# A change to a kernel

A Trainium2 kernel in Tile. Each change is traced through the code before it is run; then its result is given, and at the end why.

## The inputs

From the reference program:

~~~python
D_MODEL = 1024
BATCH = 1
SEQ = 2048
DEPTH = 1
HEAD_DIM = 64
N_Q_HEADS = 8
N_KV_HEADS = 2
Q_PER_KV = N_Q_HEADS // N_KV_HEADS
ATTN_WIDTH = N_Q_HEADS * HEAD_DIM
KV_WIDTH = N_KV_HEADS * HEAD_DIM
WINDOW = 128
ATTN_BLOCK = 128
ROPE_THETA = 10000.0
SSM_HEADS = 8
SSM_HEAD_DIM = 64
SSM_WIDTH = SSM_HEADS * SSM_HEAD_DIM
SSM_GROUPS = 2
HEADS_PER_GROUP = SSM_HEADS // SSM_GROUPS
D_STATE = 128
CONV_WIDTH = 4
CHUNK = 128
CONV_CH = SSM_WIDTH + 2 * SSM_GROUPS * D_STATE
MIX_WIDTH = ATTN_WIDTH + SSM_WIDTH
IN_PROJ = ATTN_WIDTH + 2 * KV_WIDTH + SSM_WIDTH + CONV_CH + SSM_HEADS
D_FF = -(-8 * D_MODEL // (3 * 256)) * 256
N_MOD = 6
EPS = 1e-6
kernel_name = "hymba_swa_sink_ssd_adaln_layer"
~~~

The reference program's inputs, by name, type and shape:

~~~text
x: float32 [1, 2048, 1024]
c: float32 [1, 1024]
positions: int32 [1, 2048]
w_ada: float32 [1, 1024, 6144]
b_ada: float32 [1, 6144]
norm1_w: float32 [1, 1024]
w_in: float32 [1, 1024, 2312]
conv_w: float32 [1, 4, 1024]
conv_b: float32 [1, 1024]
dt_bias: float32 [1, 8]
a_log: float32 [1, 8]
d_skip: float32 [1, 8]
attn_sinks: float32 [1, 8]
ssm_norm_w: float32 [1, 512]
w_out: float32 [1, 1024, 1024]
norm2_w: float32 [1, 1024]
w_gate_up: float32 [1, 1024, 5632]
w_down: float32 [1, 2816, 1024]
final_norm_w: float32 [1024]
~~~

## The kernel

This version passes the check below. Parts that the changes do not touch are left out, as marked.

~~~python
import math
from contextlib import ExitStack
import numpy as np
import concourse.bass as bass
import concourse.tile as tile
from concourse import mybir
from concourse.masks import make_identity
from concourse._compat import with_exitstack
F32 = mybir.dt.float32
F32R = mybir.dt.float32r
I32 = mybir.dt.int32
AF = mybir.ActivationFunctionType
ALU = mybir.AluOpType
P = 128
S = 2048
D = 1024
KT = D // P
T = 512
NB = S // T
NT = T // P
FF = 2816
NF = FF // P
G = 4
# ... lines 24 to 30 stand in the diff
TWO_PI_1 = 6.25
TWO_PI_2 = float((np.float32(2 * math.pi - 6.25).view(np.int32) & np.int32(-4096)).view(np.float32))
# ... lines 33 to 36 left out
def hymba_layer(ctx, tc, xT, crow, pos, wada, vecs, rows, wq, wkv, wz, wx, wo, wgu, wd4, wd2, outT):
    nc = tc.nc
    cst = ctx.enter_context(tc.tile_pool(name="cst", bufs=1))
    wt = ctx.enter_context(tc.tile_pool(name="wt", bufs=1))
    fw = ctx.enter_context(tc.tile_pool(name="fw", bufs=1))
    mixing, projecting = ExitStack(), ExitStack()
    sb = mixing.enter_context(tc.tile_pool(name="mix", bufs=1, side="right"))
    xp = projecting.enter_context(tc.tile_pool(name="mxp", bufs=1))
    ip = projecting.enter_context(tc.tile_pool(name="inp", bufs=1))
    pp = ctx.enter_context(tc.tile_pool(name="pp", bufs=1, space=bass.MemoryType.PSUM))
    dr = ctx.enter_context(tc.tile_pool(name="dr", bufs=1, space=bass.MemoryType.DRAM))
    def big(tag, bufs, dt=F32, pool=sb):
        return pool.tile([P, T], dt, name=tag, tag=tag, bufs=bufs)
    def pair(tag, bufs, dt=F32R, pool=sb):
        two = pool.tile([P, 2, T], dt, name=tag, tag=tag, bufs=bufs)
        return two[:, 0, :], two[:, 1, :]
    def bank(tag, bufs):
        return pp.tile([P, T], F32, name=tag, tag=tag, bufs=bufs)
    def dense():
        return bank("d", 4)
    def side_bank(i):
# ... lines 58 to 63 stand in the diff
        def m1(self):
            return small([P, 2 * P], "m1", self.n1, pool=self.pool)
        def m2(self):
# ... lines 67 to 79 stand in the diff
    nc.sync.dma_start(row, rows.broadcast_to([P, 32]))
    posi = const([P, S // P], "posi", I32, pool=ip)
# ... lines 82 to 86 left out
    ident = const([P, P], "ident", pool=cst)
    make_identity(nc, ident)
    ones = const([P, P], "ones", pool=cst)
# ... lines 90 to 113 left out
    def silu_c(i):
        cs, th = csil[:, i * T:(i + 1) * T], big("s", 3, pool=fw)
        nc.scalar.activation(th, cs, AF.Tanh, scale=0.5)
        nc.vector.scalar_tensor_tensor(cs, th, 1.0, cs, ALU.add, ALU.mult)
    mod = const([P, 48], "mod", pool=cst)
    part = const([P, 48], "part", pool=ip)
    def ada(i, m):
        w = m().rearrange("p h t -> p (h t)").bitcast(F32)
        nc.sync.dma_start(w, wada[i])
        nc.vector.tensor_tensor_reduce(w, w, csil, 0.5, b_ada[:, i:i + 1], ALU.mult, ALU.add, mod[:, i:i + 1])
    def ada_later(i):
        halves = [slice(0, T), slice(T, D)]
# ... lines 126 to 132 stand in the diff
            nc.vector.tensor_tensor_reduce(w, w, csil[:, hs], 0.5, src, ALU.mult, ALU.add, dst)
        yield
    dsh = const([P, 4], "dsh", pool=cst)
    scl1 = const([P, 8], "scl1", pool=ip)
    scl2 = const([P, 8], "scl2", pool=cst)
    sh1, gate1, sh2, gate2 = (mod[:, i * 8:(i + 1) * 8] for i in (0, 2, 3, 5))
    cos = const([P, S // P, HALF], "cos", pool=ip)
    sin = const([P, S // P, HALF], "sin", pool=ip)
    def rope_tables():
        posf = const([P, S // P], "posf", pool=ip)
        nc.vector.tensor_copy(posf, posi)
        ang = big("s", 3, pool=fw)
# ... lines 145 to 151 stand in the diff
            nc.vector.tensor_scalar(k, k, ROUND, turn, ALU.subtract, ALU.subtract)
            nc.vector.scalar_tensor_tensor(r, k, -TWO_PI_1, ang, ALU.mult, ALU.add)
            nc.vector.scalar_tensor_tensor(r, k, -TWO_PI_2, r, ALU.mult, ALU.add)
# ... lines 155 to 160 stand in the diff
        nc.vector.tensor_scalar(a.bitcast(I32), ms.bitcast(I32), 1, None, ALU.logical_shift_right)
        nc.vector.tensor_scalar(y.bitcast(I32), a.bitcast(I32), -1.0, float(0x5F3759DF), ALU.mult, ALU.add)
        if eng is nc.gpsimd:
            eng.tensor_scalar(xh, ms, -0.5, 0.0, ALU.mult, ALU.add)
            for _ in range(3):
                eng.tensor_tensor(a, y, y, ALU.mult)
                eng.tensor_tensor(b, a, xh, ALU.mult)
                eng.tensor_scalar(a, b, 1.0, 1.5, ALU.mult, ALU.add)
                eng.tensor_tensor(y, a, y, ALU.mult)
            return
        for _ in range(3):
# ... lines 172 to 174 left out
    def split(x, into):
        hi, lo = into
        nc.scalar.activation(hi, x, AF.Copy)
        split.last = nc.vector.tensor_tensor(lo, x, hi.bitcast(F32), ALU.subtract)
        return hi, lo
    split_d = {}
    def weight(src, n, key, store):
        two = wt.tile([P, 2, 528], F32R, name="w", tag="w", bufs=SPLIT)
        hi, lo = two[:, 0, :n], two[:, 1, :n]
        if key in split_d:
            nc.sync.dma_start(two[:, :, :n].bitcast(F32), split_d[key])
            return hi, lo
        raw = wt.tile([P, 528], F32, name="raw", tag="raw", bufs=RAW)
        nc.sync.dma_start(raw[:, :n], src)
        nc.scalar.activation(hi, raw[:, :n], AF.Copy)
# ... lines 190 to 197 stand in the diff
        mm3.last = nc.tensor.matmul(out, alo, bhi, start=False, stop=last)
    def square_into(acc, x, first, eng=nc.gpsimd, tmp=tmp):
        if first:
            nc.scalar.activation(acc, x, AF.Square)
        else:
            sq = tmp()[:, 0:x.shape[1]]
            nc.scalar.activation(sq, x, AF.Square)
            eng.tensor_tensor(acc, acc, sq, ALU.add)
    def rstd(acc, eng=nc.vector, st=None):
# ... lines 207 to 212 stand in the diff
        y = small([P, NT], "rstd", 5, pool=cst)[:, 0:n]
        rsqrt(y, ms, n, eng)
        return y
    def spread(y, eng=nc.vector, bc=None):
        dg, n = tmp(), y.shape[1]
        for t in range(n):
            spread.last = eng.tensor_scalar(dg[:, t * P:(t + 1) * P], ident, y[:, t:t + 1], 0.0, ALU.mult, ALU.add)
        bc = (norm_bank() if bc is None else bc)[:, 0:n * P]
        nc.tensor.matmul(bc, ones, dg[:, 0:n * P], start=True, stop=True)
        return bc
    def modulated(x, bc, scale, shift, into):
        h = tmp()
# ... lines 225 to 231 stand in the diff
        load_x.last = nc.sync.dma_start(x, xT[b, d])
        return x
    def halved(two):
# ... lines 235 to 251 stand in the diff
    xs_d = [dr.tile([8, P, T], F32, name=f"xs{b}") for b in range(NB)]
    dt_of = {}
    def staged():
        return small([P, 256], "so", 4, pool=ip)
    def rope(dst, src, heads, gt):
        s4 = src.rearrange("p (h two j) -> p h two j", two=2, j=HALF)
        d4 = dst.rearrange("p (h two j) -> p h two j", two=2, j=HALF)
        tm = big("s", 3, pool=fw)[:, :heads * 64]
        t4 = tm.rearrange("p (h two j) -> p h two j", two=2, j=HALF)
        c = cos[:, gt, :].unsqueeze(1).broadcast_to([P, heads, HALF])
        s = sin[:, gt, :].unsqueeze(1).broadcast_to([P, heads, HALF])
        for i in range(2):
            nc.vector.tensor_tensor(d4[:, :, i, :], s4[:, :, i, :], c, ALU.mult)
# ... lines 265 to 276 stand in the diff
                    ts = slice(t * P, (t + 1) * P)
                    mm3(out, h[k][0][:, ts], h[k][1][:, ts], whi[:, cs], wlo[:, cs],
                        k == 0 and i % per == 0, k == KT - 1 and i % per == per - 1)
            if kp < KT // 2 - 1 and (per == 2 or kp % 2):
                yield
# ... lines 282 to 291 stand in the diff
                        ts = slice(t * P, (t + 1) * P)
                        for c in range(2):
                            cs = slice(e * 256, e * 256 + 256)
                            mm3(qb[t][:, c * 256:c * 256 + 256], h[k][0][:, ts], h[k][1][:, ts],
                                ws[c][0][:, cs], ws[c][1][:, cs], k == 0 and c == 0, k == KT - 1 and c == 1)
                yield
# ... lines 298 to 320 stand in the diff
            ps = dense()
# ... lines 322 to 328 stand in the diff
                    mm3(ps, whi[:, ws], wlo[:, ws], h[k][0], h[k][1], k == 0, k == KT - 1)
            cin = small([P, T + 3], "cin", 2, pool=ip)
            nc.gpsimd.tensor_copy(cin[:, 0:3], halo[:, c, :])
            nc.scalar.copy(cin[:, 3:T + 3], ps)
            nc.gpsimd.tensor_copy(halo[:, c, :], cin[:, T:T + 3])
            cv, th, o = big("s", 3, pool=fw), big("s", 3, pool=fw), big("sx", 2, pool=ip)
            nc.scalar.activation(cv, cin[:, 0:T], AF.Identity, scale=conv_w[:, c, 0:1], bias=conv_b[:, c:c + 1])
            nc.scalar.activation(th, cin[:, 1:1 + T], AF.Copy, scale=conv_w[:, c, 1:2])
            nc.vector.scalar_tensor_tensor(cv, ps, conv_w[:, c, 3:4], cv, ALU.mult, ALU.add)
            nc.vector.scalar_tensor_tensor(th, cin[:, 2:2 + T], conv_w[:, c, 2:3], th, ALU.mult, ALU.add)
# ... lines 339 to 353 stand in the diff
    carry = {"state": None}
    neg_a = const([P, 8], "neg_a")
    k_ring = const([P, 2, 2, 2, P], "k_ring", F32R)
    v_ring = const([P, 4 * 192 + 64], "v_ring", F32R)
    nc.gpsimd.memset(k_ring.bitcast(F32), 0.0)
    nc.gpsimd.memset(v_ring.bitcast(F32), 0.0)
    def steps(b):
        x32 = dt_of[b].rearrange("p t h -> p (t h)")
        scr = tmp()
        u, r, s2, po, av = (scr[:, i * NT * 8:(i + 1) * NT * 8] for i in range(5))
        dt, a = small([P, NT, 8], "dtv", 1), av.rearrange("p (t h) -> p t h", h=8)
        dtf, af = dt.rearrange("p t h -> p (t h)"), a.rearrange("p t h -> p (t h)")
        nc.vector.scalar_tensor_tensor(u, x32, -1.0, x32, ALU.mult, ALU.max)
        nc.scalar.activation(u, u, AF.Exp, scale=-1.0)
        nc.vector.tensor_scalar(r, u, 2.0, None, ALU.add)
        nc.vector.reciprocal(r, r)
        nc.vector.tensor_tensor(u, u, r, ALU.mult)
        nc.vector.tensor_tensor(s2, u, u, ALU.mult)
        nc.vector.tensor_scalar(po, s2, 1.0 / 17, None, ALU.mult)
        for n in (15, 13, 11, 9, 7, 5, 3):
            nc.vector.scalar_tensor_tensor(po, po, 1.0 / n, s2, ALU.add, ALU.mult)
        nc.vector.scalar_tensor_tensor(po, po, 1.0, u, ALU.add, ALU.mult)
        nc.vector.tensor_scalar(u, x32, 0.0, None, ALU.max)
        nc.vector.scalar_tensor_tensor(dtf, po, 2.0, u, ALU.mult, ALU.add)
        nc.vector.tensor_tensor(a, dt, neg_a.unsqueeze(1).broadcast_to([P, NT, 8]), ALU.mult)
        ahi = small([P, NT, 8], "ahi", 1, F32R)
        alo = small([P, NT, 8], "alo", 1)
        nc.vector.tensor_copy(ahi, a)
        nc.vector.tensor_tensor(alo, a, ahi.bitcast(F32), ALU.subtract)
        yield
        ps = bank("st", 1)
        nc.tensor.matmul(ps[:, 0:32], upper, af, start=True, stop=True)
        nc.tensor.matmul(ps[:, 32:64], later, af, start=True, stop=True)
        nc.tensor.matmul(ps[:, 64:96], ones, af, start=True, stop=True)
        ex = small([P, 3, NT, 8], "ex", 1)
        nc.scalar.activation(ex.rearrange("p k t h -> p (k t h)"), ps[:, 0:96], AF.Exp)
        return dt, ahi, alo, ex
# ... lines 391 to 394 left out
    def attentions(b, m):
        late = []
        def values_of(sms, slots, t):
            got = {}
            def turn(j):
                if j % 2 == 0:
                    got["pT"] = [m.m4().rearrange("p h t -> p (h t)").rearrange("p (b j k) -> p b j k", b=4, j=2)
                                 for _ in range(2)]
                transposed(sms[j], got["pT"], len(slots), j % 2)
            def sums(half):
                if half == 0:
# ... lines 406 to 420 stand in the diff
            nc.tensor.transpose(ps[:, 0:P], kv[:, 0:P], ident)
            for r in range(2):
                rs = slice(r * 64, (r + 1) * 64)
                nc.scalar.copy(k_ring[rs, 0, slot, r, :], ps[rs, 0:P])
                nc.vector.tensor_tensor(k_ring[rs, 1, slot, r, :], ps[rs, 0:P],
                                        k_ring[rs, 0, slot, r, :].bitcast(F32), ALU.subtract)
            ps = bank("at", 1)
# ... lines 428 to 432 left out
            nc.vector.scalar_tensor_tensor(qlo, ps, 0.125, qhi.bitcast(F32), ALU.mult, ALU.subtract)
            st = small([P, 4, 8], "ast", 1)
            yield
            sms = []
            for j in range(4):
                if held:
                    held[0](j)
# ... lines 440 to 445 stand in the diff
                    if j == 1:
                        yield
            load_values(kv, slot)
            if held:
                yield
            held = values_of(sms, slots, t)
        for j in range(4):
            held[0](j)
# ... lines 454 to 469 left out
        for i, slot in enumerate(slots):
# ... lines 471 to 493 left out
    def transposed(sm, pT, ns, at):
        ps = bank("at", 1)
# ... lines 496 to 498 left out
        ps = ps[:, :2 * P * ns].rearrange("p (b k) -> p b k", k=P)
        hi, lo = (pT[i][:, 0:2 * ns, at, :] for i in range(2))
        nc.scalar.activation(hi, ps, AF.Copy)
        nc.vector.tensor_tensor(lo, ps, hi.bitcast(F32), ALU.subtract)
    def values(out, pT, slots, half):
        po = bank("am", 1)[:, 0:2 * P]
        for s, slot in enumerate(slots):
            for r in range(2):
                b = 2 * s + r
                vhi, vlo = (v_ring[:, at:at + P] for at in (slot * 192 + r * 64, (2 + slot) * 192 + r * 64))
# ... lines 509 to 516 stand in the diff
            hs, u = slice(4 * g, 4 * g + 4), m.m4()
            uhi, ulo = u[:, 0, :], u[:, 1, :]
# ... lines 519 to 523 left out
        def decays(u, cbt):
            sg = bank("sm", 1)
            nc.tensor.matmul(sg, later_r, u[0], start=True, stop=False)
            nc.tensor.matmul(sg, later_r, u[1], start=False, stop=True)
            dm = m.m2()
# ... lines 529 to 532 left out
        def turned(y, o, ts):
            ps = bank("st", 1)
            for c in range(4):
                nc.tensor.transpose(ps[:, c * P:(c + 1) * P], y[:, c * P:(c + 1) * P], ident)
# ... lines 537 to 548 stand in the diff
            ps = bank("st", 1)
            for c in range(4):
                nc.tensor.transpose(ps[:, c * P:(c + 1) * P], x[c], ident)
            xdt, xsd, xdte = m.m2(), m.m2(), m.m2()
# ... lines 553 to 555 left out
            ps = bank("sm", 1)
# ... lines 557 to 575 left out
            if old is not None:
                y = m.m2()
                yo = bank("st", 1)
# ... lines 579 to 582 left out
                nc.gpsimd.tensor_tensor(y, y, xsd, ALU.add)
# ... lines 584 to 589 stand in the diff
                                 xdte[:, g * 256:(g + 1) * 256], start=True, stop=True)
            new = big("state", 2)
            if old is not None:
                nc.gpsimd.tensor_tensor(by_head(new), by_head(old), bc64(etot), ALU.mult)
                nc.vector.tensor_tensor(new, new, st, ALU.add)
            else:
                nc.vector.tensor_copy(new, st)
            carry["state"] = new
            yield
            yd = bank("sm", 1)
# ... lines 600 to 605 left out
            o = m.m2()
            for g in range(2):
# ... lines 608 to 613 stand in the diff
                gs = slice(g * 256, (g + 1) * 256)
                nc.scalar.activation(y[:, gs], y[:, gs], AF.Copy, scale=rs[:, g:g + 1])
            out = (y, o, ts)
            yield
# ... lines 618 to 655 stand in the diff
        flip[0] += 1
        eng = nc.vector if flip[0] % 2 else nc.gpsimd
        eng.tensor_tensor(lo, x, hi.bitcast(F32), ALU.subtract)
    def halves(x, eng):
        two = wt.tile([P, 2, 528], F32R, name="w", tag="w", bufs=SPLIT)
        hi, lo = two[:, 0, 0:T], two[:, 1, 0:T]
        nc.scalar.activation(hi, x, AF.Copy)
        eng.tensor_tensor(lo, x, hi.bitcast(F32), ALU.subtract)
        return hi, lo
    def load_w(src):
        raw = wt.tile([P, 528], F32, name="raw", tag="raw", bufs=RAW)[:, 0:T]
        nc.sync.dma_start(raw, src)
        return raw
    def operands(s, ops, bp, bc):
# ... lines 670 to 672 left out
        for k in range(4):
# ... lines 674 to 682 left out
            for name, i, j in (("b11", 0, 0), ("b21", 1, 0), ("b22", 1, 1)):
                hi, lo = ops[name][k]
                nc.scalar.activation(hi, h[i, j], AF.Identity, bias=sh[i])
                nc.vector.scalar_tensor_tensor(lo, h[i, j], sh[i], hi.bitcast(F32), ALU.add, ALU.subtract)
            def keep(name, x):
                hi, lo = ops[name][k]
# ... lines 689 to 756 left out
    def down(b, dn, x_pool):
        x2 = []
# ... lines 759 to 762 left out
        for g in range(6):
            n = G if g < 5 else NF - 5 * G
            act = []
            for i in range(n):
                a = tmp()
                nc.sync.dma_start(a, act_d[b // 2][g * G + i, b % 2])
                hi, lo = pair("a", 8, pool=dn)
# ... lines 770 to 772 left out
            def columns(c, ts, w, at, sq=None):
                ps = dense()[:, ts]
                for i in range(n):
                    wc = slice(at + i * P, at + (i + 1) * P)
                    hi, lo = act[i]
# ... lines 778 to 780 left out
                if sq is not None:
                    square_into(sq[:, ts], x, c == 0, nc.gpsimd, tmp)
            if g < 5:
                for c in range(KT):
                    if g == 0:
                        residual()
                    columns(c, slice(0, T), halves(load_w(wd4[g, c]), nc.gpsimd if c % 2 else nc.vector), 0)
                    if g == 0 and c in (0, 2):
                        norm_of_block_before(b)
                    yield
# ... lines 791 to 797 stand in the diff
                    bc = spread(y, bc=side_bank(3))
                    for d in range(KT):
                        x, o = x2[d][:, ts], tmp()[:, ts]
                        nc.vector.scalar_tensor_tensor(o, x, fw_[:, d:d + 1], bc, ALU.mult, ALU.mult)
                        (nc.scalar if b == NB - 1 and d % 2 else nc.sync).dma_start(outT[b, d][:, ts], o)
                    yield
                for part in range(parts):
                    ts = slice(part * T // parts, (part + 1) * T // parts)
# ... lines 806 to 808 left out
                    if parts > 1:
                        drain(final(ts))
                    else:
                        finish_of[b] = final(ts)
    def norm_of_block_before(b):
        if b - 1 in finish_of:
            with tc.issue_after(mm3.last.ins):
                next(finish_of[b - 1], None)
    def drain(side):
# ... lines 818 to 853 stand in the diff
    def rest_of_ada():
        for i in (*range(16, 24), *range(32, 40), *range(24, 32), *range(40, 48)):
            yield from ada_later(i)
            if i == 39:
                nc.vector.scalar_tensor_tensor(scl2, mod[:, 32:40], 1.0, n2w, ALU.add, ALU.mult)
# ... lines 859 to 873 stand in the diff
            while sides and next(sides[0], sides) is sides:
                sides.pop(0)
    def beside(main, ratio):
        for i, _ in enumerate(main):
            yield i
            tick(ratio)
    def run(main, ratio):
        drain(beside(main, ratio))
    def finish(last):
        while last in sides:
            if next(sides[0], sides) is sides:
                sides.pop(0)
    def both(*gens):
        live = list(gens)
        while live:
            for g in list(live):
                if next(g, g) is g:
# ... lines 891 to 962 stand in the diff
            yield from quad(s, f, ops, banks(f))
    with tc.tile_pool(name="b0", bufs=1, reuse_waits="tile") as bp:
        ops = {}
        drain(operands(0, ops, bp, bcs))
        drain(beside(quads(0, ops, lambda f: [dense() for _ in range(4)]), RATIO_UP))
        finish(sides[-1] if sides else None)
    mixing.close()
# ... lines 970 to 976 stand in the diff
            if not sides:
                break
    with tc.tile_pool(name="b1", bufs=1, reuse_waits="tile") as bp:
        ops = {}
        sides.append(operands(1, ops, bp, [spread(y_of[2 + j], bc=side_bank(j)) for j in range(2)]))
        last = sides[-1]
        drain(beside(rest, 0.25))
        finish(last)
        for i, _ in enumerate(quads(1, ops, lambda f: [side_bank(i) if f % 2 else dense() for i in range(4)])):
            if i in (0, 2):
                norm_of_block_before(2)
    drain(down(2, dn, dn))
    x3 = ctx.enter_context(tc.tile_pool(name="x3", bufs=1, reuse_waits="tile"))
    drain(down(3, dn, x3))
_OUTS = [((1, S, D), "float32")]
def _layout(x, c, positions, w_ada, b_ada, norm1_w, w_in, conv_w, conv_b, dt_bias, a_log, d_skip, attn_sinks,
# ... lines 993 to 1015 left out
    wo = w_out[0]
# ... lines 1017 to 1030 left out
def kernel(**inputs):
# ... lines 1032 to 1037 left out
    got = r.results[0]["out_0_dram"]
    return np.ascontiguousarray(got.transpose(0, 3, 1, 2)).reshape(1, S, D)
~~~

## The check

Each version is built for the chip and then run in the instruction-level simulator with its race detector on. The run must end, and the outputs must be finite and agree with the reference within bounds. A version can fail by a data race, a semaphore race, a deadlock, NaN or inf, wrong values, a read of memory that it has not written, or a refusal by the build. The simulator fills memory that was never written with NaN and refuses most reads of bytes that still belong to an earlier tile. Tile gives a tile its slot at its first write; tiles of one tag take their slots in the order in which the code first writes them, while other ready work may be reordered; a deadlock over slots is found when the kernel is built.

## Change 1, to the kernel above

~~~diff
--- before.py
+++ after.py
@@ -24,7 +24,7 @@
 EPS = 1e-6
 NEG = -1e30
 RAW, SPLIT = 5, 6
-TMP, M1, M2, M4 = 9, 3, 8, 4
+TMP, M1, M2, M4 = 8, 3, 8, 4
 MIX, RATIO_UP = 1.1, 0.6
 HALF = 32
 ROPE_THETA = 10000.0
@@ -58,6 +58,8 @@
         return bank(("am", "at", "sm", "st")[i], 1)
     def tmp():
         return big("t", TMP, pool=fw)
+    def sums():
+        return big("acc", 1, pool=fw)
     class tiles:
         def __init__(self, pool, n1, n2, n4):
             self.pool, self.n1, self.n2, self.n4 = pool, n1, n2, n4
@@ -67,13 +69,13 @@
             return big("m2", self.n2, pool=self.pool)
         def m4(self):
             return self.pool.tile([P, 2, T], F32R, name="m4", tag="m4", bufs=self.n4)
-    common, extra = tiles(sb, M1, M2, M4), tiles(xp, 3, 10, 4)
+    common, extra = tiles(sb, M1, M2, M4), tiles(xp, 3, 9, 4)
     def norm_bank():
         return dense()
     def small(shape, name, bufs=2, dt=F32, pool=sb):
         return pool.tile(shape, dt, name=name, tag=name, bufs=bufs)
-    def const(shape, name, dt=F32, pool=sb):
-        return pool.tile(shape, dt, name=name, tag=name, bufs=1)
+    def const(shape, name, dt=F32, pool=sb, bufs=1):
+        return pool.tile(shape, dt, name=name, tag=name, bufs=bufs)
     vec = const([P, 116], "vec", pool=cst)
     nc.sync.dma_start(vec, vecs)
     row = const([P, 32], "row")
@@ -126,7 +128,7 @@
         ws = [big("aw", 2, pool=ip) for _ in halves]
         for w, hs in zip(ws, halves):
             nc.sync.dma_start(w, wada[i, :, hs])
-        for _ in range(3):
+        for _ in range(4):
             yield
         m, pt = mod[:, i:i + 1], part[:, i:i + 1]
         for w, hs, src, dst in zip(ws, halves, (b_ada[:, i:i + 1], pt), (pt, m)):
@@ -145,7 +147,7 @@
         ang3 = ang.rearrange("p (t j) -> p t j", j=HALF)
         nc.vector.tensor_tensor(ang3, posf.unsqueeze(2).broadcast_to([P, S // P, HALF]),
                                 invf.unsqueeze(1).broadcast_to([P, S // P, HALF]), ALU.mult)
-        for dst, turn in ((sin, 0.0), (cos, 0.25)):
+        def one(dst, turn):
             k, r = big("s", 3, pool=fw), big("s", 3, pool=fw)
             nc.vector.tensor_scalar(k, ang, 1.0 / (2 * math.pi), turn, ALU.mult, ALU.add)
             nc.vector.tensor_scalar(k, k, ROUND, None, ALU.add)
@@ -155,6 +157,10 @@
             nc.vector.scalar_tensor_tensor(r, k, -TWO_PI_3, r, ALU.mult, ALU.add)
             nc.vector.tensor_scalar(r, r, PI_IN, -PI_IN, ALU.min, ALU.max)
             nc.scalar.activation(dst.rearrange("p t j -> p (t j)"), r, AF.Sin)
+        one(sin, 0.0)
+        yield
+        one(cos, 0.25)
+        yield
     def rsqrt(y, ms, n, eng=nc.vector, tag="rsq", pool=cst):
         scr = small([P, 3, n], tag, 1, pool=pool)
         a, b, xh = (scr[:, i, :] for i in range(3))
@@ -190,8 +196,52 @@
         nc.gpsimd.tensor_tensor(lo, raw[:, :n], hi.bitcast(F32), ALU.subtract)
         if store:
             split_d[key] = dr.tile([P, 2, n], F32, name="w_" + "_".join(str(k) for k in key))
-            nc.sync.dma_start(split_d[key], two[:, :, :n].bitcast(F32))
+            put(split_d[key], two[:, :, :n].bitcast(F32), 3)
         return hi, lo
+    pending, mixer_phase = [], [True]
+    def put(dst, src, ticks):
+        if mixer_phase[0]:
+            pending.append([ticks, lambda: nc.sync.dma_start(dst, src)])
+        else:
+            nc.sync.dma_start(dst, src)
+    def plan():
+        def query(b):
+            for i in range(8):
+                c, kp = (i % 2, i // 2) if b == 0 else (i // 4, i % 4)
+                yield wq[c][kp], 512, (f"q{c}", kp), b == 1
+        def key_value(b):
+            for i in range(8):
+                yield wkv[i % 4], 528, ("kv", i % 4), b == 1 and i > 3
+        def conv_gate(b):
+            for c in range(8):
+                for half in range(2):
+                    yield wx[c, half], T, ("x", c, half), b == 0
+            for i in range(8):
+                yield wz[i // 4][i % 4], 512, (f"z{i // 4}", i % 4), b == 0
+        def output(b):
+            for c in range(8):
+                for half in range(2):
+                    yield wo[c, half], T, ("o", c, half), b == 0
+        for b in range(3):
+            yield from query(b)
+            yield from key_value(b)
+            yield from conv_gate(b)
+        yield from output(0)
+        yield from query(3)
+        yield from key_value(3)
+        yield from output(1)
+        yield from conv_gate(3)
+    planned, ahead = plan(), []
+    def fetch(n):
+        for _ in range(n):
+            spec = next(planned, None)
+            if spec is not None:
+                ahead.append(weight(*spec))
+    def take_w(n=1):
+        fetch(n - len(ahead))
+        got = [ahead.pop(0) for _ in range(n)]
+        fetch(SPLIT - n - len(ahead))
+        return got
     def mm3(out, ahi, alo, bhi, blo, first, last):
         nc.tensor.matmul(out, ahi, bhi, start=first, stop=False)
         nc.tensor.matmul(out, ahi, blo, start=False, stop=False)
@@ -207,6 +257,8 @@
         st, n = norm_bank() if st is None else st, acc.shape[1] // P
         for t in range(n):
             nc.tensor.matmul(st[:, 2 * t:2 * t + 2], acc[:, t * P:(t + 1) * P], ones[:, 0:2], start=True, stop=True)
+        return root_of(st, n, eng)
+    def root_of(st, n, eng=nc.vector):
         ms = small([P, NT], "ms", 1, pool=cst)[:, 0:n]
         nc.vector.tensor_scalar(ms, st[:, 0:2 * n].rearrange("p (t k) -> p t k", k=2)[:, :, 0], 1.0 / D, EPS,
                                 ALU.mult, ALU.add)
@@ -225,7 +277,7 @@
         nc.vector.scalar_tensor_tensor(h, x, scale, bc, ALU.mult, ALU.mult)
         hi, lo = into
         nc.scalar.activation(hi, h, AF.Identity, bias=shift)
-        nc.vector.scalar_tensor_tensor(lo, h, shift, hi.bitcast(F32), ALU.add, ALU.subtract)
+        modulated.last = nc.vector.scalar_tensor_tensor(lo, h, shift, hi.bitcast(F32), ALU.add, ALU.subtract)
         return hi, lo
     def load_x(b, d):
         x = tmp()
@@ -235,17 +287,31 @@
         return two[:, 0, :], two[:, 1, :]
     def operand():
         return pair("hl", 12, pool=ip)
-    def norm1(b, h):
-        acc = tmp()
+    def norm1(b, h, free):
+        acc, xs = sums(), []
         for d in range(KT):
-            square_into(acc, load_x(b, d), d == 0)
-        yield
+            xs.append(load_x(b, d))
+            yield
+            if d:
+                square_into(acc, xs[d - 1], d == 1)
+        square_into(acc, xs[-1], False)
+        for _ in range(3):
+            yield
         y = rstd(acc)
-        yield
-        bc = spread(y)
-        for d in range(KT):
-            h.append(modulated(load_x(b, d), bc, scl1[:, d:d + 1], sh1[:, d:d + 1], operand()))
-        yield
+        for _ in range(4):
+            yield
+        bc, ps = const([P, T], "bc", pool=ip, bufs=1), spread(y)
+        nc.scalar.copy(bc, ps)
+        for half in range(2):
+            while free[0] <= half:
+                yield
+            xs = [load_x(b, 4 * half + i) for i in range(4)]
+            yield
+            for i in range(4):
+                d = 4 * half + i
+                h.append(modulated(xs[i], bc, scl1[:, d:d + 1], sh1[:, d:d + 1], operand()))
+                if i % 2:
+                    yield
     q_d = [dr.tile([P, T], F32, name=f"q{t}") for t in range(S // P)]
     z_d = [dr.tile([P, T], F32, name=f"z{t}") for t in range(S // P)]
     kv_d = [dr.tile([P, 2 * P], F32, name=f"kv{t}") for t in range(S // P)]
@@ -265,12 +331,12 @@
             nc.vector.tensor_tensor(t4[:, :, i, :], s4[:, :, 1 - i, :], s, ALU.mult)
         for i, op in ((0, ALU.subtract), (1, ALU.add)):
             nc.gpsimd.tensor_tensor(d4[:, :, i, :], d4[:, :, i, :], t4[:, :, i, :], op)
-    def tokens(b, h, name, srcs, n, toks):
+    def tokens(h, n, toks):
         per = 2 if n == 256 else 1
         banks = [dense() for _ in range(len(toks) // per)]
         plan = [(i, t, banks[i // per][:, i % per * n:i % per * n + n]) for i, t in enumerate(toks)]
         for kp in range(KT // 2):
-            whi, wlo = weight(srcs[kp], 2 * n, (name, kp), b == (0 if name[0] == "z" else 1) and toks[-1] == NT - 1)
+            (whi, wlo), = take_w()
             for e in range(2):
                 k, cs = 2 * kp + e, slice(e * n, (e + 1) * n)
                 for i, t, out in plan:
@@ -282,10 +348,9 @@
         return [(t, out) for _, t, out in plan]
     def queries(b, h):
         if b == 0:
-            qb = [dense() for _ in range(NT)]
+            qb = [side_bank(2), side_bank(3), dense(), dense()]
             for kp in range(KT // 2):
-                ws = first_ws[kp] if kp < len(first_ws) else [weight(wq[c][kp], 512, (f"q{c}", kp), False)
-                                                              for c in range(2)]
+                ws = take_w(2)
                 for e in range(2):
                     k = 2 * kp + e
                     for t in range(NT):
@@ -298,23 +363,23 @@
             for t, ps in enumerate(qb):
                 q = extra.m2()
                 rope(q, ps, 8, t)
-                nc.sync.dma_start(q_d[t], q)
+                put(q_d[t], q, 1)
             return
         for part in range(2):
-            for t, ps in (yield from tokens(b, h, f"q{part}", wq[part], 256, range(NT))):
+            for t, ps in (yield from tokens(h, 256, range(NT))):
                 q = staged()
                 rope(q, ps, 4, b * NT + t)
-                nc.sync.dma_start(q_d[b * NT + t][:, part * 256:part * 256 + 256], q)
+                put(q_d[b * NT + t][:, part * 256:part * 256 + 256], q, 1)
             yield
     def keys_values(b, h):
         dt_of[b] = small([P, NT, 8], "dt", 3)
         for half in range(2):
-            for t, ps in (yield from tokens(b, h, "kv", wkv, 264, (2 * half, 2 * half + 1))):
+            for t, ps in (yield from tokens(h, 264, (2 * half, 2 * half + 1))):
                 kv = staged()
                 rope(kv[:, 0:P], ps[:, 0:P], 2, b * NT + t)
                 nc.scalar.copy(kv[:, P:2 * P], ps[:, P:2 * P])
                 nc.vector.tensor_tensor(dt_of[b][:, t, :], ps[:, 2 * P:2 * P + 8], dt_bias, ALU.add)
-                nc.sync.dma_start(kv_d[b * NT + t], kv)
+                put(kv_d[b * NT + t], kv, 1)
             yield
     def convolved(b, h):
         for c in range(8):
@@ -322,7 +387,7 @@
             for half in range(2):
                 if half:
                     yield
-                whi, wlo = weight(wx[c, half], T, ("x", c, half), b == 0)
+                (whi, wlo), = take_w()
                 for i in range(4):
                     k = 4 * half + i
                     ws = slice(i * P, (i + 1) * P)
@@ -339,15 +404,15 @@
             nc.gpsimd.tensor_tensor(cv, cv, th, ALU.add)
             nc.scalar.activation(th, cv, AF.Tanh)
             nc.vector.scalar_tensor_tensor(o, th, 1.0, cv, ALU.add, ALU.mult)
-            nc.sync.dma_start(xs_d[b][c], o)
+            put(xs_d[b][c], o, 2)
             yield
     def gated(b, h):
         for part in range(2):
-            for t, ps in (yield from tokens(b, h, f"z{part}", wz[part], 256, range(NT))):
+            for t, ps in (yield from tokens(h, 256, range(NT))):
                 z, th = staged(), big("s", 3, pool=fw)[:, 0:256]
                 nc.scalar.activation(th, ps, AF.Tanh, scale=0.5)
                 nc.vector.scalar_tensor_tensor(z, th, 1.0, ps, ALU.add, ALU.mult)
-                nc.sync.dma_start(z_d[b * NT + t][:, part * 256:part * 256 + 256], z)
+                put(z_d[b * NT + t][:, part * 256:part * 256 + 256], z, 1)
             yield
     spill = [dr.tile([8, P, T], F32, name=f"mix{b}") for b in range(NB)]
     mid = [dr.tile([8, P, T], F32, name=f"mid{b}") for b in range(NB)]
@@ -406,15 +471,19 @@
                     got["out"] = m.m2()
                 values(got["out"], got["pT"], slots, half)
                 if half:
-                    nc.sync.dma_start(spill[b][0:4, :, t * P:(t + 1) * P].rearrange("c p t -> p c t"),
-                                      got["out"].rearrange("p (c t) -> p c t", c=4))
+                    put(spill[b][0:4, :, t * P:(t + 1) * P].rearrange("c p t -> p c t"),
+                        got["out"].rearrange("p (c t) -> p c t", c=4), 2)
             return turn, sums
-        held = None
+        def load(t):
+            q, kv = m.m2(), m.m1()
+            nc.sync.dma_start(kv, kv_d[b * NT + t])
+            nc.sync.dma_start(q, q_d[b * NT + t])
+            return q, kv
+        held, nxt = None, load(0)
+        yield
+        yield
         for t in range(NT):
-            gt = b * NT + t
-            q, kv = m.m2(), m.m1()
-            nc.sync.dma_start(kv, kv_d[gt])
-            nc.sync.dma_start(q, q_d[gt])
+            gt, (q, kv) = b * NT + t, nxt
             slot = gt % 2
             slots = [slot] if gt == 0 else [1 - slot, slot]
             ps = bank("am", 1)
@@ -440,6 +509,8 @@
                 sms.append(scores(m, st, qhi, qlo, slots, j))
                 if j == 3:
                     probabilities(st, sms, slots)
+                if j == 2 and t + 1 < NT:
+                    nxt = load(t + 1)
                 yield
                 if held and j % 2:
                     held[1](j // 2)
@@ -509,8 +580,22 @@
                 phi, plo = (pT[i][:, b].rearrange("p j q -> p (j q)") for i in range(2))
                 mm3(po, vhi, vlo, phi, plo, b == 0, b == 2 * len(slots) - 1)
         nc.scalar.copy(out[:, half * 2 * P:(half + 1) * 2 * P], po)
-    def ssds(b, stepping, m):
+    def ssds(b, m):
+        def load_xs(t):
+            xl = m.m4().bitcast(F32).rearrange("p h t -> p (h t)").rearrange("p (c t) -> p c t", c=8)
+            nc.sync.dma_start(xl, xs_d[b][:, :, t * P:(t + 1) * P].rearrange("c p t -> p c t"))
+            return xl
+        def load_z(t):
+            z = m.m2()
+            nc.sync.dma_start(z, z_d[b * NT + t])
+            return z
+        stepping = steps(b)
+        next(stepping)
+        next_xs, next_z = load_xs(0), load_z(0)
+        yield
+        yield
         dt, ahi, alo, ex = yield from stepping
+        yield
         ub = upper.unsqueeze(1).broadcast_to([P, 4, P])
         dst, out = spill[b], None
         def factors(t, g):
@@ -537,12 +622,10 @@
             o3 = o.rearrange("p (c t) -> p c t", c=4)
             for c in range(4):
                 nc.scalar.activation(o3[:, c, :], ps[:, c * P:(c + 1) * P], AF.Copy, scale=snw[:, c:c + 1])
-            nc.sync.dma_start(dst[4:8, :, ts].rearrange("c p t -> p c t"), o3)
+            put(dst[4:8, :, ts].rearrange("c p t -> p c t"), o3, 2)
         for t in range(NT):
             ts = slice(t * P, (t + 1) * P)
-            xl, z = m.m4().bitcast(F32).rearrange("p h t -> p (h t)").rearrange("p (c t) -> p c t", c=8), m.m2()
-            nc.sync.dma_start(xl, xs_d[b][:, :, ts].rearrange("c p t -> p c t"))
-            nc.sync.dma_start(z, z_d[b * NT + t])
+            xl, z = next_xs, next_z
             x = [xl[:, c, :] for c in range(8)]
             ecs, edte, etot = (ex[:, i, t, :] for i in range(3))
             u = factors(t, 0)
@@ -584,6 +667,8 @@
             else:
                 y = xsd
             yield
+            if t + 1 < NT:
+                next_xs = load_xs(t + 1)
             st = bank("st", 1)
             for g in range(2):
                 nc.tensor.matmul(st[:, g * 256:(g + 1) * 256], btok[:, g * P:(g + 1) * P],
@@ -608,6 +693,8 @@
                 nc.scalar.activation(o[:, g * 256:(g + 1) * 256], y[:, g * 256:(g + 1) * 256], AF.Square,
                                      accum_out=ss[:, g:g + 1])
             nc.vector.tensor_scalar(ss, ss, 1.0 / 256, EPS, ALU.mult, ALU.add)
+            if t + 1 < NT:
+                next_z = load_z(t + 1)
             rs = small([P, 2], "rs", 2)
             rsqrt(rs, ss, 2, nc.gpsimd, "rss", sb)
             for g in range(2):
@@ -618,38 +705,37 @@
         yield
         turned(*out)
         yield
-    def out_proj(b, y_of, into, bank_of, norm=None):
-        mix = []
+    def mixed(b, c, into):
+        m = tmp()
+        nc.sync.dma_start(m, spill[b][c])
+        return split(m, into)
+    def out_proj(b, y_of, mix, bank_of, weights, norm):
+        acc = sums()
         for c in range(KT):
-            m = tmp()
-            nc.sync.dma_start(m, spill[b][c])
-            mix.append(split(m, into(c)))
-            if c % 4 == 3:
-                yield
-        acc = tmp()
-        for c in range(KT):
-            ps = bank_of(c)
+            ps, x = bank_of(c), tmp()
+            nc.sync.dma_start(x, xT[b, c])
             for half in range(2):
                 if half:
                     yield
-                whi, wlo = weight(wo[c, half], T, ("o", c, half), b == 0)
+                whi, wlo = weights(c, half)
                 for i in range(4):
                     k = 4 * half + i
                     ws = slice(i * P, (i + 1) * P)
                     mm3(ps, whi[:, ws], wlo[:, ws], mix[k][0], mix[k][1], k == 0, k == KT - 1)
-            x = tmp()
-            nc.sync.dma_start(x, xT[b, c])
             nc.vector.scalar_tensor_tensor(x, ps, gate1[:, c:c + 1], x, ALU.mult, ALU.add)
-            nc.sync.dma_start(mid[b][c], x)
+            put(mid[b][c], x, 1)
             square_into(acc, x, c == 0)
             yield
-        def root():
-            y_of[b] = rstd(acc, st=norm and norm())
-        if norm is None:
-            pending.append([4, root])
-        else:
-            root()
-        yield
+        norm(lambda bank: y_of.__setitem__(b, rstd(acc, st=bank)))
+    def out_proj_later(b, y_of, pool):
+        mix = []
+        for c in range(KT):
+            mix.append(mixed(b, c, pair("mo", 8, pool=pool)))
+            if c % 4 == 3:
+                yield
+        yield from out_proj(b, y_of, mix, lambda c: side_bank(c % 2),
+                            lambda c, half: weight(wo[c, half], T, ("o", c, half), False),
+                            lambda root: root(side_bank(2)))
     act_d = [dr.tile([NF, 2, P, T], F32, name=f"act{s}") for s in range(2)]
     flip = [0]
     def lower(lo, x, hi):
@@ -791,7 +877,7 @@
             else:
                 ws = [halves(load_w(wd2[c]), nc.gpsimd if c % 2 else nc.vector) for c in range(4)]
                 parts = 2 if b == NB - 1 else 1
-                acc = tmp()
+                acc = sums()
                 def final(ts):
                     y = rstd(acc[:, ts], st=side_bank(2))
                     yield
@@ -818,36 +904,42 @@
         for _ in side:
             pass
     def first_norm():
-        accs, h, x0, ws = [tmp(), tmp()], [], [], []
+        accs, h, x0, tables = [tmp(), tmp()], [], [], rope_tables()
+        next(tables)
+        for i in range(2):
+            silu_c(i)
         for d in range(KT):
             x = extra.m2()
             x0.append(x)
-            last_load = nc.sync.dma_start(x, xT[0, d])
-        for d in range(2):
-            ada(8 + d, common.m4)
-            ada(d, extra.m4)
+            nc.sync.dma_start(x, xT[0, d])
         for d in range(KT):
             square_into(accs[d % 2], x0[d], d < 2, nc.vector)
         acc = accs[0]
         nc.vector.tensor_tensor(acc, acc, accs[1], ALU.add)
         st = side_bank(0)
-        y = rstd(acc, st=st)
+        for t in range(NT):
+            nc.tensor.matmul(st[:, 2 * t:2 * t + 2], acc[:, t * P:(t + 1) * P], ones[:, 0:2], start=True, stop=True)
+        next(tables)
+        ada(8, common.m4)
+        ada(0, extra.m4)
+        fetch(2)
+        y = root_of(st, NT)
         bc = spread(y, bc=side_bank(1))
+        ada(9, common.m4)
         for d in range(KT):
             nc.vector.scalar_tensor_tensor(scl1[:, d:d + 1], mod[:, 8 + d:9 + d], 1.0, n1w[:, d:d + 1],
                                            ALU.add, ALU.mult)
             h.append(modulated(x0[d], bc, scl1[:, d:d + 1], sh1[:, d:d + 1], operand()))
+            if d + 1 < KT:
+                ada(1 + d, extra.m4)
             if d + 2 < KT:
                 ada(10 + d, common.m4)
-                ada(2 + d, extra.m4)
-            if d % 2 == 0 and d < 6:
-                ws.append([weight(wq[c][d // 2], 512, (f"q{c}", d // 2), False) for c in range(2)])
-        return h, last_load, ws
+            if d in (1, 3):
+                fetch(2)
+        return h
     with tc.manual_schedule(engines={mybir.EngineType.PE, mybir.EngineType.DVE, mybir.EngineType.SP}):
-        for i in range(2):
-            silu_c(i)
-        h, last_load, first_ws = first_norm()
-        rope_tables()
+        h = first_norm()
+        first_done = mm3.last = modulated.last
     nc.scalar.activation(neg_a, a_log, AF.Exp)
     nc.vector.tensor_scalar(neg_a, neg_a, -1.0, None, ALU.mult)
     nc.vector.tensor_scalar(vec[:, 72:112], vec[:, 72:112], 0.5, None, ALU.mult)
@@ -859,15 +951,16 @@
             if i == 31:
                 nc.vector.tensor_tensor(dsh, sh2[:, 4:8], sh2[:, 0:4], ALU.subtract)
         nc.vector.tensor_scalar(gate2, gate2, 0.5, None, ALU.mult)
-    y_of, sides, due, pending, ada_rest = {}, [], [0.0], [], []
+    y_of, sides, due, background = {}, [], [0.0], []
     def tick(ratio):
         for entry in list(pending):
             entry[0] -= 1
             if entry[0] == 0:
                 pending.remove(entry)
                 entry[1]()
-        if ada_rest:
-            next(ada_rest[0], None)
+        for g in list(background):
+            if next(g, g) is g:
+                background.remove(g)
         due[0] += ratio
         while due[0] >= 1.0:
             due[0] -= 1.0
@@ -891,72 +984,74 @@
                     live.remove(g)
                 else:
                     yield
-    stepping = {}
-    def prepared(b):
-        stepping[b] = steps(b)
-        next(stepping[b])
-    def norm_ahead(b, at):
-        h = []
-        g = norm1(b, h)
-        next(g)
-        pending.extend([[n, lambda: next(g)] for n in at])
-        return h
-    def take(g, n):
-        for _ in range(n):
-            next(g)
-    with tc.manual_schedule(engines={mybir.EngineType.PE}):
-        run(queries(0, h), 0)
-        with tc.issue_after(last_load.ins):
-            nxt = norm_ahead(1, (17, 21))
-        rest = rest_of_ada()
-        ada_rest.append(rest)
-        run(keys_values(0, h), 0)
-        prepared(0)
+    def norm_ahead(b, halves):
+        h, free = [], [halves]
+        background.append(norm1(b, h, free))
+        return h, free
+    def gated_freeing(b, h, free, ratio):
+        for i in beside(gated(b, h), ratio):
+            if i == 5:
+                free[0] = 2
+    def loads(b, mix, turns, into):
+        for cs in turns:
+            for c in cs:
+                mix.append(mixed(b, c, into(c)))
+            yield
+    def out_now(b, mix):
+        yield from out_proj(b, y_of, mix, lambda c: dense(), lambda c, half: take_w()[0],
+                            lambda root: pending.append([4, lambda: root(dense())]))
+    with tc.manual_schedule(engines={mybir.EngineType.PE, mybir.EngineType.SP}):
+        with tc.issue_after(first_done.ins):
+            run(queries(0, h), 0)
+            nxt, free = norm_ahead(1, 1)
+            background.append(rest_of_ada())
+            run(keys_values(0, h), 0)
         att = attentions(0, common)
         sides.append(att)
         run(convolved(0, h), 0.5)
-        run(gated(0, h), 0.5)
-        sides[:] = [both(att, ssds(0, stepping[0], extra))]
+        gated_freeing(0, h, free, 0.5)
+        sides[:] = [both(att, ssds(0, extra))]
         mix0 = sides[0]
-        h = nxt
-        nxt = norm_ahead(2, (16, 22))
+        h, (nxt, free) = nxt, norm_ahead(2, 1)
         run(queries(1, h), MIX)
         run(keys_values(1, h), MIX)
-        prepared(1)
         run(convolved(1, h), MIX)
-        run(gated(1, h), MIX)
-        mix1 = both(attentions(1, common), ssds(1, stepping[1], extra))
+        gated_freeing(1, h, free, MIX)
+        mix1 = both(attentions(1, common), ssds(1, extra))
         sides.append(mix1)
         h = nxt
         run(queries(2, h), MIX)
         run(keys_values(2, h), MIX)
-        prepared(2)
-        nxt = norm_ahead(3, (16, 22))
+        nxt, free = norm_ahead(3, 0)
         run(convolved(2, h), MIX)
         finish(mix0)
-        out = out_proj(0, y_of, lambda c: operand(), lambda c: dense())
-        g = gated(2, h)
-        take(g, 4)
-        for _ in range(4):
-            tick(MIX)
-        take(out, 2)
-        run(g, MIX)
-        run(out, MIX)
+        mix = []
+        background.append(loads(0, mix, [[0], [1], [2], [3], [], [4, 5], [6, 7]], lambda c: operand()))
+        run(gated(2, h), MIX)
+        free[0] = 1
+        run(out_now(0, mix), MIX)
+        free[0] = 2
+        while len(nxt) < KT:
+            tick(0)
         h = nxt
-        run(queries(3, h), MIX)
-        out = out_proj(1, y_of, lambda c: operand() if c % 2 else halved(extra.m4()), lambda c: dense())
         finish(mix1)
-        sides.append(attentions(2, common))
-        take(out, 2)
+        mix, att = [], attentions(2, common)
+        background.append(loads(1, mix, [[], [0], [1], [2], [3], [4], [5], [6], [7]],
+                                lambda c: operand() if c % 2 else halved(extra.m4())))
+        run(queries(3, h), 0)
+        sides.append(att)
         run(keys_values(3, h), 0.5)
-        prepared(3)
-        run(out, 0.5)
+        run(out_now(1, mix), 0.5)
         run(convolved(3, h), 0.5)
         bcs = [spread(y_of[b], bc=side_bank(2 + b)) for b in range(2)]
         run(gated(3, h), 0.5)
-        drain(rest)
-        finish(sides[0] if sides else None)
-    sides.extend([attentions(3, common), ssds(2, stepping[2], common), ssds(3, stepping[3], common)])
+        while background or pending:
+            tick(0)
+        finish(att)
+        while pending:
+            tick(0)
+    mixer_phase[0] = False
+    sides.extend([attentions(3, common), ssds(2, common), ssds(3, common)])
     projecting.close()
     def quads(s, ops, banks):
         for f in range(NF):
@@ -970,7 +1065,7 @@
     dn = ctx.enter_context(tc.tile_pool(name="dn", bufs=1, side="right", reuse_waits="tile"))
     with tc.tile_pool(name="op", bufs=1, reuse_waits="tile") as op:
         for b in (2, 3):
-            sides.append(out_proj(b, y_of, lambda c: pair("mo", 8, pool=op), lambda c: side_bank(c % 2), lambda: side_bank(2)))
+            sides.append(out_proj_later(b, y_of, op))
         drain(beside(down(0, dn, dn), 0.36))
         rest = down(1, dn, dn)
         for _ in beside(rest, 0.8):
~~~

### Trace

1. Hunks in order.
- `TMP` goes 9 to 8. New `sums()` is a tile of tag "acc", one slot, pool fw. Extra m2 goes 10 to 9; `const` gains `bufs`.
- `ada_later` waits four turns. `rope_tables` becomes a generator.
- `put` defers stores through `pending`; `plan`/`fetch`/`take_w` prefetch weights into tag "w".
- `rstd` is split into `rstd` and `root_of`. `norm1` runs in the background and copies its spread to an SBUF tile "bc".
- `tokens`, `queries`, `keys_values`, `convolved` and `gated` take planned weights and use `put`. `queries(0)` uses side banks 2 and 3.
- Attention and SSD load one block ahead; `steps` moves into `ssds`.
- `out_proj` splits into `out_now` and `out_proj_later`, both with `acc = sums()`. `down` also takes `acc = sums()`.
- `first_norm` and the driver are rearranged. SP becomes manual in the mixer phase.

2. Does the weight order match its consumers? `query(0)` yields c=i%2, kp=i//2, and `take_w(2)` takes c=0,1 for each kp. Later blocks use part=i//4, kp=i%4. The driver consumes q, kv, x, z for blocks 0, 1, 2, then o(0), q(3), kv(3), o(1), x(3), z(3). `plan` yields exactly that.

3. Can a "w" slot be rewritten by SP before its deferred store in SP order? With single takes, weight j is fetched at take j-5 and weight j+6 at take j+1. In kv there is one yield per two takes, so six takes contain exactly three ticks, and `put(..., 3)` fires at the third, ahead of take j+1. Elsewhere there is a tick per take. Stored x, z, q, kv and o are re-read many takes later, so no read of `split_d` precedes its store. This holds with no margin in kv.

4. First norm. `fetch(2)` three times gives six live weights in six slots. Eight x0 tiles are live in nine extra m2 slots. The "s" tag holds ang, k, r, which is three; `silu_c` comes after sin's k and r have ended. Is mod ready? d=0 needs columns 8 and 0, given by `ada(8)`, `ada(0)`. d=1 needs 9 and 1, from the explicit `ada(9)` and `ada(1 + d)`. d=7 needs 15 and 7, from d=5 and d=6. All are written before use.

5. `steps` inside `ssds`: tags "dtv", "ahi", "alo", "ex" have one slot, and `ssds(1)` starts only after mix0 ends. "dt" has three slots; dt(3) is written after `finish(mix0)`, when dt(0) is no longer read. Its `scr` lives over a few turns as one tmp tile.

6. Tag "acc" in the mixer phase. `norm_ahead(3, 0)` starts before `convolved(2)`. It yields 8+3 times and traces `rstd` at its twelfth turn, within the 16 ticks of that loop. `out_now(0)` opens its acc later, after `gated(2)`. Its root fires four ticks after the end, before `out_now(1)`, whose own root fires in `convolved(3)` before `spread(y_of[b])`. No overlap there.

7. Tag "acc" after the mixer. `sides` is emptied by `finish`, then receives `out_proj_later(2)` and `(3)`, beside `drain(beside(down(0, dn, dn), 0.36))`. Which turns does `out_proj_later(2)` need? Turns 1 and 2 load mix (c=3, c=7). Turns 3 and 4 are c=0, with the first acc write in turn 4. Turn 18 ends c=7. The root, `norm(...)`, is traced only in turn 19. Its acc is thus held from turn 4 to turn 19.

8. `down(0)` yields 8 times in each of groups 0 to 4, 40 in all. At that point 40*0.36 = 14.4 turns have run, plus a residue in `due` below 1: 14 or 15. The side is near c=5 or c=6, so its acc is open. Now `acc = sums()` opens a second tile in the same single slot. The line that hands acc to `columns` is left out, but `final` reads `acc[:, ts]` and `columns` has `square_into(sq[:, ts], ...)`. The first write of down(0)'s acc must wait for the release of out_proj(2)'s.

9. Can that release arrive? PE is not manual here, so unrelated work may run ahead, and a mere overlap might resolve. Follow the banks. Block 0 has parts=1, so `finish_of[b] = final(ts)` is deferred. Yields inside group 5 stand partly in left-out lines; with 8 of them, 48*0.36 = 17.28, giving 17 or 18 turns. Turn 19 would need about ten or more.
`down(1)` then runs g=0, c=0, and before its yield calls `norm_of_block_before(1)`. This traces `rstd(acc[:, ts], st=side_bank(2))`, writing an "sm" tile. Only afterwards do the side's last turns trace `root(side_bank(2))`, also "sm", one slot.

10. The cycle: down(0)'s acc needs out_proj(2)'s acc released. That needs the root matmuls of out_proj(2), which write the later "sm" tile. First writes of one tag keep code order, so the earlier "sm" tile, written by `final` of block 0, must come first. That matmul reads down(0)'s acc, which has no slot. The loop is closed and independent of engine timing.

11. Tmp adds pressure too. With acc blocked, the `sq` tiles of c=1..7 in down(0) wait for the Pool add and hold 7 of the 8 "t" slots. Any later c of out_proj(2) needs x and sq at once, two slots. In the old code acc was `tmp()`, so the two accumulators had separate slots and these adds were not blocked.

12. Remaining places. `mixer_phase[0] = False` is set after `while pending: tick(0)`, so no deferred store is lost. `queries(0)` uses "sm" and "st" before any side starts. Copying the spread on ScalarE from PSUM to SBUF is a legal fp32 read. The x load in `out_proj`, moved before the matmuls, has its own tmp tile and is written before `scalar_tensor_tensor`.

13. Weighing: the prefetch and deferred stores hold. The one-slot "acc" shared by a held-open side generator and `down` forms a slot cycle with "sm". It would be found when the kernel is built, before any value is computed. The doubt is the number of yields in group 5's left-out lines. The forecast is a deadlock over slots.

Verdict before the run: it deadlocks (chance of passing: 14 in 100).

### Result

The version deadlocked.

~~~text
DeadlockException: Deadlock detected!
Tile x2_15028 (needed by I-15029, InstDMACopy from kernel.py::848) is waiting for a slot of tag 'x2' (without tag= or offset=, a tile's tag is its name) of pool 'dn' (bufs=8); all of that tag's slots are held by x2_13637, x2_13658, x2_13699, x2_13720, x2_13741, x2_14855, x2_14915, x2_14976.
Tile acc_14695 (needed by I-14704, InstActivation from kernel.py::251) is waiting for a slot of tag 'acc' (without tag= or offset=, a tile's tag is its name) of pool 'fw' (bufs=1); all of that tag's slots are held by acc_13762.
Tile t_14835 (needed by I-14836, InstDMACopy from kernel.py::854) is waiting for a slot of tag 't' (without tag= or offset=, a tile's tag is its name) of pool 'fw' (bufs=8); all of that tag's slots are held by t_14713, t_14741, t_14752, t_14782, t_14793, t_14804, t_14808, t_14832.
Tile raw_15299 (needed by I-15300, InstDMACopy from kernel.py::753) is waiting for a slot of tag 'raw' (without tag= or offset=, a tile's tag is its name) of pool 'wt' (bufs=5); all of that tag's slots are held by raw_15110, raw_15148, raw_15186, raw_15225, raw_15263.
Tile w_15112 (needed by I-15113, InstActivation from kernel.py::748) is waiting for a slot of tag 'w' (without tag= or offset=, a tile's tag is its name) of pool 'wt' (bufs=6); all of that tag's slots are held by w_14859, w_14919, w_14980, w_15032, w_15073, w_15094.
If the tiles on a line above must be live at the same time, raise bufs= for their tag or give some of them another tag.
  line 1131, in kernel: build(nc, arrays)
  line 1124, in build: with tile.TileContext(nc, schedule_with_timeline_sim=True) as tc:
~~~

## Trying a fix

Steps 7 to 10 found it: acc_14695 likely is the accumulator of down(0), acc_13762 that of out_proj(2), with bufs=1; the full 't' line is step 11. out_proj_later needs its own accumulator; pool op has it only then, whereas a second slot in fw would burden the mixer.

~~~diff
--- before.py
+++ after.py
@@ -710,6 +710,5 @@
         nc.sync.dma_start(m, spill[b][c])
         return split(m, into)
-    def out_proj(b, y_of, mix, bank_of, weights, norm):
-        acc = sums()
+    def out_proj(b, y_of, mix, bank_of, weights, norm, acc):
         for c in range(KT):
             ps, x = bank_of(c), tmp()
@@ -736,5 +735,5 @@
         yield from out_proj(b, y_of, mix, lambda c: side_bank(c % 2),
                             lambda c, half: weight(wo[c, half], T, ("o", c, half), False),
-                            lambda root: root(side_bank(2)))
+                            lambda root: root(side_bank(2)), big("oacc", 1, pool=pool))
     act_d = [dr.tile([NF, 2, P, T], F32, name=f"act{s}") for s in range(2)]
     flip = [0]
@@ -1000,5 +999,5 @@
     def out_now(b, mix):
         yield from out_proj(b, y_of, mix, lambda c: dense(), lambda c, half: take_w()[0],
-                            lambda root: pending.append([4, lambda: root(dense())]))
+                            lambda root: pending.append([4, lambda: root(dense())]), sums())
     with tc.manual_schedule(engines={mybir.EngineType.PE, mybir.EngineType.SP}):
         with tc.issue_after(first_done.ins):
~~~

The two late projections run one after the other, so one slot of "oacc" serves both, and each final of down is traced before the next down opens "acc". The earlier "sm" tile no longer waits for the later one. Pool op grows by 2 KiB per partition beside 32 KiB of "mo"; the space freed by b0 likely covers that. A race or wrong value in the mixer, hidden so far by the build, remains the larger risk. Chance of passing: 80 in 100.

The patched version passed the check.

The pass confirms that the shared slot was the fault; no run tested step 10's "sm" loop alone, and the patched version was not run on a chip. The patch cures the fault and undoes no line of the change's purpose: it costs one slot of 2 KiB per partition in pool `op`. That b0's space covers it was a guess at left-out lines. "Steps 7 to 10 found it" is too wide: the message shows step 11's blockage, not step 10's.

## Why change 1 failed

The deciding rule is that tiles of one tag are first written in code order, each only when a slot is free. It comes from the check's description; the message gives the slot counts. The passing kernel was protected because both accumulators came from `tmp()`, with nine slots, so the second could open while the first was still held.

On a chip. The build stops while the instructions are being ordered, so no program exists and nothing reaches a chip.

The trace in hindsight. The forecast was right. Steps 7 to 9 found the shared slot and counted 17 or 18 turns; the ids fit 17, with x of column 7 just loaded. Step 11, "7 of the 8", is the blockage that the message prints.

Step 10's "sm" loop, which step 13 puts first, appears nowhere in the message: no "sm" tile waits there for a slot. It stays a second possible loop, not run on its own.

Step 3 is false in "Elsewhere there is a tick per take": `queries(0)` does `take_w(2)` per yield, two takes per tick, though it stores no weight.

Steps 8 and 9 rested on left-out lines for the acc write and group 5's yields. The deadlock, and the pass of the patched version once the two accumulators had separate slots, bear out that they overlap.

To carry over. When an accumulator moves from a many-slot tag to a one-slot tag, count the generators that hold it open side by side. Then check whether anything that the first still needs to finish, such as a slot of the temporaries' tag, can come only after the second accumulator is written.
